# A change to a kernel

A Trainium2 kernel in raw Bass. Each change is traced through the code before it is run; then its result is given, and at the end why.

## The inputs

From the reference program:

~~~python
D_MODEL = 1024
BATCH = 1
SEQ = 256
DEPTH = 1
N_MIXERS = 4
EPS = 1e-6
CONV_WIDTH = 31
HGRN_EXPAND = 128
HGRN_HEADS = D_MODEL // HGRN_EXPAND
HGRN_CHUNK = 64
POOL_WINDOWS = (2, 4, 8, 16)
POOL_GROUPS = len(POOL_WINDOWS)
POOL_DIM = D_MODEL // POOL_GROUPS
SB_HEADS = 16
SB_HEAD_DIM = D_MODEL // SB_HEADS
SB_BLOCK = 128
MOE_GROUPS = 4
MOE_EXPERTS_PER_GROUP = 8
MOE_EXPERTS = MOE_GROUPS * MOE_EXPERTS_PER_GROUP
MOE_TOP_K = 2
MOE_HIDDEN = D_MODEL // 2
MOE_BLOCK = 128
DEPTH_2 = 2
N_A = DEPTH_2 // 2
N_B = DEPTH_2 - N_A
H_A = 16
NOPE_A = 64
ROPE_A = 32
V_A = 64
Q_LORA = 768
KV_LORA = 256
WIDTH_A = H_A * V_A
QBLOCK = 128
H_B = 16
HD_B = 64
WIDTH_B = H_B * HD_B
MOBA_BLOCK = 256
MOBA_TOPK = 3
QCHUNK = 8
THETA = 10000.0
LN_EPS = 1e-5
RMS_EPS = 1e-6
ALPHA = (2 * DEPTH_2) ** 0.25
BETA = (8 * DEPTH_2) ** (-0.25)
_drawn_inputs = setup_inputs
def setup_inputs(seed=0):
    out = dict(first_inputs(seed))
    for name, value in second_inputs(seed + 1).items():
        if name != "x":
            out[name + "_2"] = value
    return out
def setup_inputs(seed=0):
    import zlib
    import numpy as np
    out = dict(_drawn_inputs(seed))
    spreads = {}
    factors = {'ada_b': 3.007,
     'norm_mix_g': 5.403,
     'conv_b_in': 8.0,
     'conv_b_dw': 7.356,
     'conv_ln_g': 4.909,
     'conv_ln_b': 6.692,
     'moe_b_rg': 8.0,
     'moe_b_re': 8.0,
     'mla_q_norm_2': 8.0,
     'mla_kv_norm_2': 8.0}
    for name, (base, spread) in spreads.items():
        noise = np.random.default_rng([zlib.crc32(name.encode()), seed]).standard_normal(out[name].shape)
        drawn = base * np.exp(spread * noise) if base else spread * noise
        out[name] = __import__('jax').numpy.asarray(drawn.astype(out[name].dtype))
    for name, factor in factors.items():
        out[name] = (out[name] * factor).astype(out[name].dtype)
    return out
~~~

## The kernel

This version passes the check below. Parts that the changes do not touch are left out, as marked.

~~~python
from contextlib import ExitStack
import numpy as np
import concourse.bass as bass
from concourse import mybir
ALU = mybir.AluOpType
ACT = mybir.ActivationFunctionType
F32 = mybir.dt.float32
I32 = mybir.dt.int32
AX = mybir.AxisListType
P = 128
T = 256
NT = T // P
D = 1024
KD = D // P
TAPS = 31
EXPERTS = 32
GROUPS = 4
PER_GROUP = EXPERTS // GROUPS
CHOICES = GROUPS + EXPERTS
HIDDEN = 512
KF = HIDDEN // P
SLOTS_A = 2 * T
WIN = 64
PADDED = SLOTS_A + WIN
NOWHERE = SLOTS_A
BIG = 1e30
EPS = 1e-6
LN_EPS = 1e-5
ALPHA = 4 ** 0.25
HEADS = 16
NOPE, ROPE = 64, 32
QK = NOPE + ROPE
HD = 64
KQ = 768 // P
KKV = 256 // P
SCALE_A = QK ** -0.5
SCALE_B = HD ** -0.5
# ... lines 38 to 43 stand in the diff
LOOPS = EXPERTS // BODY - 1
PEELED = EXPERTS - LOOPS * BODY
FIRST = 3
PE_TAPS = (3, 3, 3, 3, 3, 3, 3, 5)
POOL_TAPS = (9, 9, 9, 9, 9, 9, 9, 8)
PRODUCTS = 3
SUMS = 3
LAST = KD - 1
PE_ORDER = (0, 1, 2, 3, 4, LAST, 5, 6)
DIAGS = 8
SPLIT = 704
PAIRS = HEADS // 2
COMBINED = (0, 1, 4, 5, 2, 3, 6, 7)
LATE = (29, 30, 31)
Y_SUMMED = 3
EARLY = 2
VALUE_PARTS = (3, 3, 3, 3, 2, 2, 0)
FILLED = 7
OUT_PARTS = {6: ((0, 0, 2),), 7: ((1, 0, 2),), 8: ((0, 2, 4), (1, 2, 4)), 9: ((0, 4, 6), (1, 4, 6))}
OUT_DONE = 6
C_IDENT, C_ONES = 0, P
TOK_GROUPS = ((0, 4), (4, 7), (7, 8))
R_STRICT, R_IOTA = 0, P
R_IOTA32 = R_IOTA
R_IOTA2 = P + SLOTS_A
R_COLS = 2 * P + SLOTS_A
A_MASK, A_COS, A_SIN = 0, T, 2 * T
A_COLS = 3 * T
B_COLS = 2 * T
# ... lines 73 to 81 left out
def two_blocks(nc, A, out):
    with ExitStack() as ctx:
# ... lines 84 to 86 left out
        def sem(name):
            if name not in sems:
                sems[name] = ctx.enter_context(nc.semaphore(name))
            return sems[name]
        R0 = RING * SLOT
        R = R0 + KD * T
        arena = sb("arena", [P, R + 13312])
        consts = sb("consts", [P, 2 * P])
        par = sb("par", [P, PAR])
        mod = sb("mod", [P, 48])
        der = sb("der", [P, 40])
        table = sb("table", [1, 4 * EXPERTS + 4], I32)
        ps = [ctx.enter_context(nc.psum_tensor(f"bank{i}", [P, 512], F32)) for i in range(8)]
        def area(off, k, n):
            return arena[:, off:off + k * n].rearrange("p (k n) -> p k n", k=k)
        ident = consts[:, C_IDENT:C_IDENT + P]
        ones = consts[:, C_ONES:C_ONES + P]
        def col(name, j=0):
            return par[:, COL[name] + j:COL[name] + j + 1]
        a1, a2 = der[:, 8:16], der[:, 16:24]
        own = der[:, 28:28 + 2 * NT * BODY].rearrange("p (b q) -> p b q", b=BODY)
        eps6, eps5 = der[:, 24:25], der[:, 25:26]
        xT = area(R0, KD, T)
        sq = area(R + 2048, KD, T)
        h = area(R + 4096, KD, T)
        u = area(R + 6144, KD, TAPS - 1 + T)
        y = area(R + 8432, KD, T)
        sg = area(R + 10480, 4, T)
        diag = area(R, DIAGS, P)
        cact = area(R + 12288, KD, 32)
        ada_rows = arena[:, R + 1024:R + 1536]
        pool_sum = area(R + 12544, SUMS, T)
        product = area(R + 11504, PRODUCTS, T)
        y_sum = sq[:, KD - 1, :]
# ... lines 121 to 133 stand in the diff
        squares, square_sums, std_tok, rstd_tok = (token_stats[:, 0:6].rearrange("p (t g) -> p t g", t=NT), token_stats[:, 8:10],
                                                   token_stats[:, 10:12], token_stats[:, 12:14])
        waste = area(R + 2048, NT, D)
        iota_down = arena[:, R + 1792:R + 1792 + EXPERTS]
        xg = area(R, KD, PADDED)
        xw = [area(R + 4608 + b * KD * WIN, KD, WIN) for b in range(BODY)]
        first_xw = arena[:, R + 4608:R + 4608 + 2 * KD * WIN].rearrange("p (e k n) -> p e k n", e=2, k=KD)
        hid = arena[0:WIN, R + 5632:R + 5632 + HIDDEN]
        extra = R + 6144
        weighted = [area(R + 10880 + b * NT * P, NT, P) for b in range(BODY)]
        y_e = arena[:, R + 11392:R + 11904]
# ... lines 145 to 151 stand in the diff
        gate = area(R + 2048, KD, T)
        v = area(R + 4096, NT, D)
        o = area(R + 6144, KD, T)
        sq2 = o
        x_raw = area(R + 8192, KD, T)
        eps_var = arena[:, R + 10240:R + 10240 + T]
        raw = area(R + 6144, 4, 2 * T)
        prob = area(R + 8192, 4, 3 * P)
        prob_t = area(R + 9728, 4, 3 * P)
        ac = arena[:, R + 11264:R + 11264 + A_COLS]
        std2 = arena[:, R + 12032:R + 12288]
        smin = area(R + 12288, 4, 2)
        ssum = area(R + 12296, 4, 2)
        srec = area(R + 12304, 4, 2)
        wrope = area(R + 12352, KD, ROPE)
        fold = arena[:, R + 12608:R + 12608 + ROPE]
        last_stats = arena[:, R + 12640:R + 12664]
        shift = arena[:, R + 12664:R + 12664 + NT]
        qb = area(QUERIES * SLOT, KD, T)
        kb = area(QUERIES * SLOT + 2048, KD, T)
        raw_b = area(KEYS * SLOT, KD, T)
        turned = area(KEYS * SLOT + 2048, KD, T)
        x_rows = area(R, NT, D)
        affine = area(KEYS * SLOT, 4, D)
        stats = area(R + 12312, NT, 20)
        def start_of(s):
            return extra if s == EXTRA else s * SLOT
        def slot(s, k=KD, n=512):
            return area(start_of(s), k, n)
# ... lines 181 to 200 left out
        for j in range(KD):
            plan(("proj1", j), j % 2)
        for g, banks in enumerate(((2, 3), (4, 7), (0, 0))):
# ... lines 204 to 260 left out
            if layer:
                plan("last", 2)
            for t in range(NT):
                for half in range(2):
                    if layer == 0:
                        plan(("back", t, half), 4 + 2 * t + half, readers=4)
        def may_fill(pe, name):
            b, _, before, _ = use[name]
            if before:
                pe.wait_ge(sem(f"bank{b}_read"), before)
            return ps[b]
        def filled(eng, name):
            b, n, _, _ = use[name]
            eng.wait_ge(sem(f"bank{b}_full"), n + 1)
            return ps[b]
        def full(name):
            return sem(f"bank{use[name][0]}_full")
        def read(name):
            return sem(f"bank{use[name][0]}_read")
        def moved(eng, name):
            b, _, _, after = use[name]
            eng.wait_ge(sem(f"bank{b}_read"), after)
        def partly_moved(eng, name, n):
            b, _, before, _ = use[name]
            eng.wait_ge(sem(f"bank{b}_read"), before + n)
        def adds_before(m):
            j = next(c for c in range(KD) if m < sum(POOL_TAPS[:c + 1]))
            return m - j if m > sum(POOL_TAPS[:j]) else m - j + 1
        def adds_through(j):
            return sum(POOL_TAPS[:j + 1]) - (j + 1)
# ... lines 291 to 304 stand in the diff
                chunk((kind, n), s, [(whole(s), A["w_glu"][n])], ("glu_g", 2 * n + 1))
            else:
                chunk((kind, n), s, [(whole(s), A["w_conv_out"][n])], ("proj1", 4 * n + 3))
        CHUNKS_A = len(chunks)
        loads = []
        for e in range(EXPERTS):
            loads += [("gate", e), ("up", e)] + ([("down", e - 1)] if e else [])
        loads.append(("down", EXPERTS - 1))
        MATRIX = {"gate": 0, "up": 1, "down": 2}
# ... lines 314 to 320 stand in the diff
                follows[name] = loads[n - RING - int(n > JOIN)]
                home[name] = home[follows[name]]
        back = [name for name in loads[-RING - 1:] if home[name] != EXTRA]
        assert [home[name] for name in back[RING_C:]] == [QUERIES, KEYS]
        def next_c():
            return home[back[(len(chunks) - CHUNKS_A) % RING_C]]
        for n in range(2):
            s = next_c()
            chunk(("cq", n), s, [(whole(s), A["w_cq"][n])], ("cq", 4 * n + 3))
        for n in range(2):
            s = next_c()
            chunk(("gate", 0, n), s, [(whole(s), A["w_gate_a"][n])], ("gate", 0, 4 * n + 3))
        s = next_c()
        chunk("ukv", s, [(whole(s), A["w_ukv"][0])], ("v1", 1, 1))
        for n in range(4):
            s = next_c()
            chunk(("uq", n), s, [(whole(s, KQ * 384), A["w_uq"][n])], ("qr", n))
        for n in range(2):
            s = next_c()
            chunk(("wo", 0, n), s, [(whole(s), A["w_out_a"][n])], ("out", 0, 1, n))
        for kind, w in (("kv", A["w_kv"]), ("in", A["w_in_b"])):
            for n in range(4):
                s = next_c()
                if n < 2:
                    last = ("raw", int(kind == "in"), 4 * n + 3)
                else:
                    last = ("v2", 1, n - 2) if kind == "kv" else ("gate", 1, 4 * n - 5)
                chunk((kind, n), s, [(whole(s), w[n])], last)
        for n in range(2):
            s = next_c()
            chunk(("wo", 1, n), s, [(whole(s), A["w_out_b"][n])], ("out", 1, 1, n))
        landed, place, count = {}, {}, [0] * (RING + 1)
        first_half, halves_landed = {}, [0] * (RING + 1)
        def in_halves(name):
            kind, e = follows.get(name, ("down", 0))
            return (kind != "down" and e < FIRST) or (name[0] != "down" and name[1] in LATE)
        for i, (name, s, parts, _) in enumerate(chunks):
            if i == CHUNKS_A:
                for of in loads:
                    count[home[of]] += 16
                    landed[of] = count[home[of]]
                    if in_halves(of):
                        halves_landed[home[of]] += 16
                        first_half[of] = halves_landed[home[of]]
            count[s] += 16 * len(parts)
            landed[name], place[name] = count[s], s
        assert {place["cq", 0], place["wo", 1, 1]}.isdisjoint({QUERIES, KEYS})
        def arrived(eng, name):
            eng.wait_ge(sem(f"slot{place[name]}"), landed[name])
            return place[name]
        gu_full, silu_done, hid_ready = sem("gate_up_full"), sem("silu_done"), sem("hidden_ready")
        t_full, t_moved = sem("turned_full"), sem("turned_moved")
        y_full, y_moved, win_ready = sem("down_full"), sem("down_moved"), sem("window_ready")
        GU_BANK, Y_BANK, T_BANK = ps[0], ps[1], ps[3]
        ACC = ps[4:8]
        C_T = BODY
        expert_w = [A["w_expert_gate"], A["w_expert_up"], A["w_expert_down"]]
        def overflow(eng):
            eng.wait_ge(sem("table_ready"), 1)
            most = eng.value_load(table[0:1, EXPERTS:EXPERTS + 1], min_val=0, max_val=T)
            return most > WIN
        S_P1, S_P2, S_W1, S_W2 = 1000, 1002, 1004, 1006
        block = ctx.enter_context(nc.Block())
        @block.sync
        def _(sp):
            def load(i):
                _, s, parts, _ = chunks[i]
                for dst, src in parts:
                    sp.dma_start(dst, src).then_inc(sem(f"slot{s}"), 16)
            sp.dma_start(par[:, :], A["vectors"]).then_inc(sem("par_in"), 16)
            sp.dma_start(consts[:, :], A["k_base"]).then_inc(sem("consts_in"), 16)
            sp.dma_start(arena[:, R0:R], A["x_columns"]).then_inc(sem("x_in"), 16)
            rows, at = SLOT // 4, place["glu", 0] * SLOT
            for i in range(4):
# ... lines 395 to 404 stand in the diff
            def load_matrix(name, lo=0, n=SLOT):
                kind, e = name
                s = home[name]
                src = expert_w[MATRIX[kind]][e:e + 1].rearrange("e p n -> p (e n)")
# ... lines 409 to 415 stand in the diff
                name = loads[n]
                if n == JOIN:
                    filled(sp, ("gather", 1, KD - 1))
                    load_matrix(name)
                    n += 1
                    continue
                before = follows[name]
                pair = loads[n:n + 2]
                if name[0] == "gate" and name[1] in LATE:
                    released(before)
                    released(follows[pair[1]])
                    for lo in (0, SLOT // 2):
                        for of in pair:
                            load_matrix(of, lo, SLOT // 2)
                    n += 2
                elif before[0] == "gate" and before[1] < FIRST:
                    sp.wait_ge(sem("gate_up_half"), before[1] + 1)
                    for of in pair:
                        load_matrix(of, 0, SLOT // 2)
                    released(before)
                    for of in pair:
                        load_matrix(of, SLOT // 2, SLOT // 2)
                    n += 2
                else:
                    released(before)
                    load_matrix(name)
                    n += 1
            with sp.If(overflow(sp)):
                sp.wait_ge(y_full, EXPERTS)
                with sp.Fori(0, EXPERTS) as e:
                    sp.wait_ge(sem("over_done"), e * 3 + 1)
                    for m in range(3):
                        sp.dma_start(whole(m), expert_w[m][bass.ds(e, 1)].rearrange("e p n -> p (e n)")) \
                            .then_inc(sem("over_in"), 16)
                sp.wait_ge(sem("over_done"), 3 * EXPERTS + 1)
            for i in range(CHUNKS_A, len(chunks)):
                n = i - CHUNKS_A
                s = chunks[i][1]
                if n >= RING_C:
                    filled(sp, chunks[i - RING_C][3])
                else:
                    released(back[n])
                load(i)
            sp.wait_ge(sem("turned"), 2 * KD)
            for layer in range(2):
                for at, name in ((0, "ln_g_2"), (1, "ln_b_2")):
                    sp.dma_start(affine[:, 2 * layer + at, :], A[name][layer:layer + 1, :].broadcast_to((P, D))) \
                        .then_inc(sem("affine_in"), 16)
            for t in range(NT):
                for side, lo, hi in (("left", 0, SPLIT), ("right", SPLIT, D)):
                    sp.wait_ge(sem(f"out_{side}"), t + 1)
                    sp.dma_start(out[0, t * P:(t + 1) * P, lo:hi], x_rows[:, t, lo:hi]) \
                        .then_inc(sem("out_done"), 16)
            sp.wait_ge(sem("out_done"), 16 * 2 * NT)
        @block.gpsimd
        def _(pool):
# ... lines 472 to 474 left out
            for c in range(KD):
                j = PE_ORDER[c]
                for w in range(PE_TAPS[j]):
                    if made >= DIAGS:
                        pool.wait_ge(sem("diag_used"), made - DIAGS + 1)
                    pool.tensor_scalar(diag[:, made % DIAGS, :], ident, col("conv_w_dw", w * KD + j), 0.0,
                                       ALU.mult, ALU.add).then_inc(sem("diag_ready"), 1)
                    made += 1
                total_ = pool_sum[:, c % SUMS, :]
                if c >= SUMS:
                    pool.wait_ge(sem("sums_used"), c - SUMS + 1)
                for i in range(1, POOL_TAPS[c]):
                    pool.wait_ge(sem("product_ready"), added + i + 1)
                    if i == 1:
                        left = product[:, added % PRODUCTS, :]
                    else:
                        pool.wait_ge(sem("pool_added"), added + i - 1 - c)
                        left = total_
                    pool.tensor_tensor(total_, left, product[:, (added + i) % PRODUCTS, :], ALU.add) \
                        .then_inc(sem("pool_added"), 1)
                added += POOL_TAPS[c]
                if c == Y_SUMMED:
                    moved(pool, ("conv", 0))
                    moved(pool, ("conv", 1))
                    pool.tensor_tensor(y_sum, y[:, 0, :], y[:, 1, :], ALU.add).then_inc(sem("y_summed"), 1)
                if c == Y_SUMMED + 1:
                    moved(pool, ("conv", 2))
                    pool.wait_ge(sem("y_summed"), 1)
                    pool.tensor_tensor(y_sum, y_sum, y[:, 2, :], ALU.add).then_inc(sem("y_summed"), 1)
# ... lines 504 to 513 stand in the diff
                pool.tensor_copy(own[:, b, :].unsqueeze(2), ranks[:, :, bass.ds(e, 1)]).then_inc(sem("own_ready"), 1)
# ... lines 515 to 521 stand in the diff
                ranks = small[:, 0:P].rearrange("p (q e) -> p q e", q=2 * NT)
# ... lines 523 to 529 stand in the diff
            first_window(1)
            for half in range(2):
                for j in range(KD):
                    moved(pool, ("gather", half, j))
            with pool.Fori(1, LOOPS) as it:
                for b in range(BODY):
                    pool.wait_ge(t_full, it * BODY + (b + 1))
                    window(it * BODY + b, 0, b, win_ready)
            for b in range(PEELED):
                pool.wait_ge(t_full, LOOPS * BODY + b + 1)
                window(LOOPS * BODY + b, 0, b, win_ready)
            pool.sem_inc(sem("over_done"), 1)
            with pool.If(overflow(pool)):
                pool.wait_ge(sem("combined"), 1)
                with pool.Fori(0, EXPERTS) as e:
                    pool.wait_ge(sem("over_in"), e * 48 + 48)
                    for r in range(1, 4):
                        pool.wait_ge(sem("over_done"), e * 3 + r)
                        window(e, r, 0, sem("over_window"))
            added = [0]
            def add_squares(ready, base, first, n):
                for k in range(1, n):
                    pool.wait_ge(sem(ready), base + k + 1)
                    if added[0]:
                        pool.wait_ge(sem("squares_added"), added[0])
                    pool.tensor_tensor(sq2[:, first, :], sq2[:, first, :], sq2[:, first + k, :], ALU.add) \
                        .then_inc(sem("squares_added"), 1)
                    added[0] += 1
            add_squares("squared3", 0, 0, KD)
            add_squares("squared5", 0, 0, KQ)
# ... lines 560 to 608 left out
        def _(act):
# ... lines 610 to 647 left out
                    act.activation(product[:, m % PRODUCTS, :], u[:, j, w:w + T], ACT.Copy,
                                   scale=col("conv_w_dw", w * KD + j)).then_inc(sem("product_ready"), 1)
                    made[0] += 1
            sigmoid(0)
            for j in range(KD):
                before = 4 if j < KD - 1 else 2
                products(j, 0, before)
                if j < KD - 1:
                    sigmoid(j + 1)
                else:
                    ada_row(4, 0, 2)
                products(j, before, POOL_TAPS[j])
                if j >= 2 and j < KD - 1:
                    convolved(j - 2)
            convolved(5)
            ada_row(6, 2, 2)
            convolved(6)
            act.wait_ge(sem("sums_used"), KD)
            bank = ps[use["late"][0]]
            act.activation(y[:, LAST, :], bank[:, 0:T], ACT.Copy).then_inc(read("late"), 1)
            act.activation(std[:, 0:1], eps6, ACT.Sqrt)
            for j in range(KD):
                act.wait_ge(sem("centred1"), j + 1)
                act.activation(sq[:, j, :], y[:, j, :], ACT.Square).then_inc(sem("squared1"), 1)
            norm_std("var1", D, eps6)
            for j in range(KD):
                act.wait_ge(sem("normed1"), j + 1)
                act.activation(h[:, j, :], y[:, j, :], ACT.Silu, bias=col("conv_ln_b", j)) \
                    .then_inc(sem("act_ready"), 1)
# ... lines 677 to 683 stand in the diff
                lo, hi = TOK_GROUPS[g]
                bank = filled(eng, ("tok", 1 if g == 2 else t, g))
                at = t * P if g == 2 else 0
                return bank[:, at:at + (hi - lo) * P]
            for g in range(3):
                if g == 1:
                    act.activation(std_tok[:, 0:1], eps6, ACT.Sqrt)
                for t in range(NT):
                    bank = tok_bank(act, t, g)
                    act.activation(waste[:, t, TOK_GROUPS[g][0] * P:TOK_GROUPS[g][1] * P], bank, ACT.Square,
                                   accum_out=squares[:, t, g:g + 1]).then_inc(sem("squares_ready"), 1)
            act.wait_ge(sem("square_sums"), 1)
            act.activation(std_tok, square_sums, ACT.Sqrt, bias=eps6, scale=1.0 / D).then_inc(sem("std_tok"), 1)
            act.wait_ge(sem("rstd_tok"), 1)
            for g in range(3):
                lo, hi = TOK_GROUPS[g]
                for t in range(NT):
                    bank = tok_bank(act, t, g)
                    act.activation(h2_tok[:, t, lo * P:hi * P], bank, ACT.Copy, scale=rstd_tok[:, t:t + 1]) \
                        .then_inc(sem("tok_moved"), 1)
            ada_row(10, 2, 2)
            act.wait_ge(sem("group_shifted"), 1)
            act.activation(small[:, 80:88], small[:, 80:88], ACT.Exp).then_inc(sem("group_exp"), 1)
            act.wait_ge(sem("pair_shifted"), 1)
            act.activation(small[:, 88:90], small[:, 88:90], ACT.Exp).then_inc(sem("pair_exp"), 1)
            for j in range(KD):
                name = ("first", j)
                bank = filled(act, name)
                act.activation(first_xw[:, :, j, :], bank[:, 0:2 * WIN].rearrange("p (e n) -> p e n", e=2), ACT.Identity,
# ... lines 713 to 754 left out
            act.dma_start(ac, A["k_mla"]).then_inc(sem("mla_in"), 16)
            act.dma_start(arena[:, R + 12352:R + 12352 + KD * ROPE], A["w_rope"][0]).then_inc(sem("wrope_in"), 16)
# ... lines 757 to 850 left out
            act.dma_start(ac[:, A_COS:A_COS + B_COLS], A["k_moba"]).then_inc(sem("moba_in"), 16)
# ... lines 852 to 869 left out
        def _(pe):
# ... lines 871 to 878 left out
            def project(name, w, lo, m, rhs, k0=0, n=T, at=0, part=0, tiles=KD, done=True, ready=None,
                        order=range(KD)):
                bank = ps[use[name][0]]
                for i, k in enumerate(order[0:tiles]):
# ... lines 883 to 913 left out
            def keep_busy(bank, n):
                for _ in range(n):
# ... lines 916 to 1011 left out
            def proj1(j):
                w = slot(arrived(pe, ("proj1", j // 4)))
                may_fill(pe, ("proj1", j))
                project(("proj1", j), w, (j % 4) * P, P, h,
                        ready=(lambda k: pe.wait_ge(sem("act_ready"), k + 1)) if j == 0 else None)
            def token_major(g):
                lo, hi = TOK_GROUPS[g]
                for t in range(NT):
                    bank = may_fill(pe, ("tok", t, g)) if g < 2 or t == 0 else ps[use["tok", t, g][0]]
                    at = t * P if g == 2 else 0
                    for j in range(lo, hi):
                        moved(pe, ("proj1", j))
# ... lines 1024 to 1027 left out
            def logits(first, last):
                bank = may_fill(pe, "logit_rows") if first == 0 else ps[use["logit_rows"][0]]
                pe.wait_ge(sem("wr2_ready"), 1)
                for k in range(first, last):
                    moved(pe, ("proj1", k))
                    mm = pe.matmul(bank[0:CHOICES, 0:T], wr2[:, k, :], xT[:, k, :], start=(k == 0), stop=(k == KD - 1))
                if last == KD:
                    mm.then_inc(full("logit_rows"), 1)
            for j in range(4):
                proj1(j)
            ada_columns(8, 0, 2, 2 * P)
            proj1(4)
            token_major(0)
            proj1(5)
            pe.wait_ge(sem("router_in"), 32)
            bank = may_fill(pe, "shift_row")
            for k in range(KD):
                pe.matmul(bank[0:1, 0:CHOICES], mod[:, 24 + k:25 + k], wr[:, k, :], start=(k == 0), stop=False)
            pe.matmul(bank[0:1, 0:CHOICES], ones[0:1, 0:1], brow, start=False, stop=True) \
                .then_inc(full("shift_row"), 1)
            proj1(6)
            bank = may_fill(pe, "shift_all")
            moved(pe, "shift_row")
            pe.matmul(bank[:, 0:CHOICES], ones[0:1, :], shift_row, start=True, stop=True).then_inc(full("shift_all"), 1)
            logits(0, 4)
            proj1(7)
            logits(4, 7)
            token_major(1)
            token_major(2)
            logits(7, KD)
            bank = may_fill(pe, "logit")
            moved(pe, "logit_rows")
            for t in range(NT):
                mm = pe.transpose(bank[:, t * 64:t * 64 + CHOICES], logit_rows[:, t * P:(t + 1) * P],
                                  ident[0:CHOICES, 0:CHOICES])
            mm.then_inc(full("logit"), 1)
            bank = may_fill(pe, "rank")
            ada(10, 2)
            keep_busy(bank, 1)
# ... lines 1067 to 1073 stand in the diff
                      skip_group_check=True)
            pe.matmul(bank[:, EXPERTS:2 * EXPERTS], ones, picked[0], start=False, stop=True,
                      skip_group_check=True).then_inc(full("rank"), 1)
            bank = may_fill(pe, "count")
            for t in range(NT):
                mm = pe.matmul(bank[:, 0:EXPERTS], ones, picked[t], start=(t == 0), stop=(t == NT - 1))
            mm.then_inc(full("count"), 1)
            for j in range(KD):
                name = ("first", j)
                bank = may_fill(pe, name)
                if j == 0:
                    pe.wait_ge(sem("tok_moved"), 2 * len(TOK_GROUPS))
                    keep_busy(bank, 1)
                for t in range(NT):
                    pe.wait_ge(sem("first_sel"), t + 1)
                    mm = pe.matmul(bank[:, 0:2 * WIN], h2_tok[:, t, j * P:(j + 1) * P], first_sel[:, t, :],
                                   start=(t == 0), stop=(t == NT - 1))
                mm.then_inc(full(name), 1)
            def gather(half):
                for j in range(KD):
                    name = ("gather", half, j)
                    bank = may_fill(pe, name)
                    for t in range(NT):
                        pe.wait_ge(sem("sel_ready"), t + 1)
                        mm = pe.matmul(bank[:, 0:T], h2_tok[:, t, j * P:(j + 1) * P],
                                       sel[:, t, half * T:(half + 1) * T], start=(t == 0), stop=(t == NT - 1))
                    mm.then_inc(full(name), 1)
            pe.wait_ge(sem("bank0_read"), BEFORE_EXPERTS[0])
            def gate_up(b, wu, wg, ready=None, ks=range(KD)):
                for k in ks:
# ... lines 1104 to 1109 left out
            def turn(b):
                for t in range(NT):
                    lo = KF * WIN + t * P
                    pe.transpose(T_BANK[:, lo:lo + P], weighted[b][:, t, :], ident)
# ... lines 1114 to 1132 left out
            def landed_first(name):
                if name in first_half:
                    pe.wait_ge(sem(f"half{home[name]}"), first_half[name])
                else:
                    landed_whole(name)
            def landed_whole(name):
                pe.wait_ge(sem(f"slot{home[name]}"), landed[name])
            def begin(e, b, first=False):
# ... lines 1141 to 1143 left out
                for kind in ("gate", "up"):
                    landed_first((kind, e))
                wu, wg = slot(home["up", e]), slot(home["gate", e])
# ... lines 1147 to 1154 left out
                for kind in ("gate", "up"):
                    if (kind, e) in first_half:
                        landed_whole((kind, e))
                gate_up(b, wu, wg, ready, range(KD // 2, KD)).then_inc(gu_full, 1)
            def finish(e, b, second=False, third=False):
# ... lines 1160 to 1169 left out
                w = slot(home[name], KF, D)
# ... lines 1171 to 1208 left out
            for n in range(2):
                w = slot(arrived(pe, ("cq", n)))
                for j in range(4 * n, 4 * n + 4):
                    may_fill(pe, ("cq", j))
                    project(("cq", j), w, (j % 4) * P, P, x_raw,
                            ready=(lambda k: pe.wait_ge(sem("x_raw"), k + 1)) if j == 0 else None,
                            order=COMBINED if j == 0 else range(KD))
# ... lines 1216 to 1409 left out
            for n, kind in enumerate(("kv", "in")):
                for j in range(KD):
                    if j % 4 == 0:
                        w = slot(arrived(pe, (kind, j // 4)))
# ... lines 1414 to 1418 left out
                if n == 0:
                    w = slot(arrived(pe, (kind, 2)))
# ... lines 1421 to 1427 left out
                    arrived(pe, (kind, 3))
                else:
                    for j in range(KD):
                        if j % 4 == 0:
                            w = slot(arrived(pe, (kind, 2 + j // 4)))
# ... lines 1433 to 1444 left out
        def _(dve):
            steps = [0]
            def then(ins):
                steps[0] += 1
                ins.then_inc(sem("vector_step"), 1)
# ... lines 1450 to 1505 left out
            def tap(j, i):
                to, w, side = ps[use[("conv", j)][0]][:, 0:T], PE_TAPS[j] + POOL_TAPS[j] + i, j % 2
                done = sem("tap_odd" if side else "tap_even")
                if i == 0:
# ... lines 1510 to 1513 left out
                    ins = dve.tensor_scalar(to, u[:, j, w:w + T], col("conv_w_dw", w * KD + j), col("conv_b_dw", j),
                                            ALU.mult, ALU.add)
                else:
                    dve.wait_ge(done, taps_done[side])
                    ins = dve.scalar_tensor_tensor(out=to, in0=u[:, j, w:w + T], scalar=col("conv_w_dw", w * KD + j),
                                                   in1=to, op0=ALU.mult, op1=ALU.add)
                if w == TAPS - 1:
                    ins.then_inc(sem("chain_odd" if side else "chain_even"), 1)
                else:
                    ins.then_inc(done, 1)
# ... lines 1524 to 1542 left out
                moved(dve, ("conv", j))
                dve.scalar_tensor_tensor(out=y[:, j, :], in0=bank[:, 0:T], scalar=-1.0 / D, in1=y[:, j, :],
                                         op0=ALU.mult, op1=ALU.add).then_inc(sem("centred1"), 1)
            modulation(6)
            dve.wait_ge(sem("centred1"), KD)
            rstd = rstd_of("var1")
            for j in range(KD):
                dve.scalar_tensor_tensor(out=y[:, j, :], in0=y[:, j, :], scalar=col("conv_ln_g", j), in1=rstd,
                                         op0=ALU.mult, op1=ALU.mult).then_inc(sem("normed1"), 1)
            for j in range(KD):
                bank = filled(dve, ("proj1", j))
                dve.scalar_tensor_tensor(out=xT[:, j, :], in0=bank[:, 0:T], scalar=mod[:, 16 + j:17 + j],
                                         in1=xT[:, j, :], op0=ALU.mult, op1=ALU.add) \
                    .then_inc(read(("proj1", j)), 1)
                if j == 4:
                    modulation(8)
                    then(dve.scalar_tensor_tensor(out=a2, in0=mod[:, 32:40], scalar=1.0,
                                                  in1=par[:, COL["norm_ffn_g"]:COL["norm_ffn_g"] + 8],
                                                  op0=ALU.add, op1=ALU.mult))
                    dve.wait_ge(sem("router_in"), 32)
                    dve.tensor_tensor(wr2, wr, a2.unsqueeze(2).broadcast_to((P, KD, CHOICES)), ALU.mult) \
                        .then_inc(sem("wr2_ready"), 1)
                if j == 5:
                    bank = filled(dve, "shift_row")
                    dve.tensor_copy(shift_row, bank[0:1, 0:CHOICES]).then_inc(read("shift_row"), 1)
                if j == 6:
                    bank = filled(dve, "shift_all")
                    dve.tensor_copy(shift_all, bank[:, 0:CHOICES]).then_inc(read("shift_all"), 1)
            def tmp(at, n, e):
                return small[:, at:at + n * e].rearrange("p (t e) -> p t e", t=n)
# ... lines 1573 to 1579 stand in the diff
            dve.wait_ge(sem("squares_ready"), 2 * len(TOK_GROUPS))
            dve.tensor_reduce(square_sums, squares, AX.X, ALU.add).then_inc(sem("square_sums"), 1)
            dve.wait_ge(sem("std_tok"), 1)
            dve.reciprocal(rstd_tok, std_tok).then_inc(sem("rstd_tok"), 1)
            dve.wait_ge(sem("rstd_tok"), 1)
            bank = filled(dve, "logit")
            moved(dve, "shift_all")
            dve.wait_ge(sem("iota_down"), 1)
            logit = tmp(0, NT, CHOICES)
            for t in range(NT):
                ins = dve.scalar_tensor_tensor(out=logit[:, t, :], in0=bank[:, t * 64:t * 64 + CHOICES],
                                               scalar=rstd_tok[:, t:t + 1], in1=shift_all, op0=ALU.mult, op1=ALU.add)
                if t == 0:
                    ins.then_inc(sem("first_logit"), 1)
            ins.then_inc(read("logit"), 1)
            dve.wait_ge(sem("first_logit"), 1)
            moved(dve, "logit")
            gmax, m1, m2, mn = small[:, 72:74], small[:, 74:76], small[:, 76:78], small[:, 78:80]
            def first_max(values, n, most, cand, picked):
                then(dve.tensor_reduce(most, values, AX.X, ALU.max))
                for t in range(NT):
                    ins = dve.scalar_tensor_tensor(out=cand[:, t, :], in0=values[:, t, :], scalar=most[:, t:t + 1],
                                                   in1=iota_down[:, 0:n], op0=ALU.is_equal, op1=ALU.mult)
                    if t < NT - 1:
                        ins.then_inc(sem("first_half"), 1)
                        first[0] += 1
                then(ins)
                dve.wait_ge(sem("first_half"), first[0])
                then(dve.tensor_reduce(mn, cand, AX.X, ALU.min))
                then(dve.tensor_tensor(picked, cand, wide(mn, n), ALU.is_equal))
# ... lines 1610 to 1612 left out
            glog, elog = logit[:, :, 0:GROUPS], logit[:, :, GROUPS:CHOICES]
# ... lines 1614 to 1630 left out
            iota = rc[:, R_IOTA:R_IOTA + SLOTS_A]
# ... lines 1632 to 1693 left out
            dve.tensor_copy(table[0:1, :], row).then_inc(sem("table_ready"), 1)
# ... lines 1695 to 1794 left out
            def query_add(g, b, first, last):
                q, turn = raw[:, b, 0:T], raw[:, b, T:2 * T]
                dve.wait_ge(sem("q_cos"), g + 1)
                for c in range(first, last):
                    part = slice(ROPE * c, ROPE * (c + 1))
                    ins = dve.tensor_tensor(qh[NOPE:QK, 4 * g + c, :], q[part], turn[part], ALU.add)
                if last == 4:
                    ins.then_inc(sem("q_ready"), 1)
# ... lines 1803 to 1862 left out
            def residual(name, x, parts):
# ... lines 1864 to 1868 left out
                for at, part in parts:
                    ins = dve.bn_stats(at, x[:, part])
                then(ins)
# ... lines 1872 to 1922 left out
            for n in range(2):
                for j in range(KD):
# ... lines 1925 to 1927 left out
                    for lo in range(0, P, half_hd):
                        to = lo + half_hd if lo % HD == 0 else lo - half_hd
                        ins = dve.tensor_tensor(turned[to:to + half_hd, j, :], bank[lo:lo + half_hd, 0:T],
                                                ac[lo:lo + half_hd, A_SIN:A_SIN + T], ALU.mult)
                        if lo < P - half_hd:
                            steps[0] += 1
                            ins.then_inc(sem("vector_step"), 1)
                    ins.then_inc(read(name), 1)
# ... lines 1936 to 1946 left out
def laid_out(a):
    vectors = [a[name].reshape(-1, P).T for name, _ in VECTORS]
# ... lines 1949 to 1953 left out
    out = {
# ... lines 1955 to 1957 left out
        "w_router": tiles(np.concatenate([a["moe_w_rg"][0], a["moe_w_re"][0]], 1), CHOICES),
# ... lines 1959 to 1973 left out
    for name in ("gate", "up", "down"):
        w = a["moe_w_" + name][0]
        out["w_expert_" + name] = w.reshape(EXPERTS, -1, P, w.shape[2]).transpose(0, 2, 1, 3) \
            .reshape(EXPERTS, P, SLOT)
    return {name: np.ascontiguousarray(v) for name, v in out.items()}
def shape_constants():
# ... lines 1980 to 1999 left out
    return {"k_base": base, "k_route": route, "k_mla": mla, "k_moba": moba}
def kernel(**inputs):
# ... lines 2002 to 2004 left out
    arrays, A = {}, {}
# ... lines 2006 to 2008 left out
    for name, a in given.items():
        arrays[f"in_{name}"] = a
        A[name] = nc.dram_tensor(f"in_{name}", a.shape, mybir.dt.from_np(a.dtype), kind="ExternalInput").ap()
    out = nc.dram_tensor("out_0", (1, T, D), F32, kind="ExternalOutput").ap()
    two_blocks(nc, A, out)
    r = run_bass_kernel_spmd(nc, [arrays], core_ids=[0])
    return r.results[0]["out_0"]
~~~

## The check

Each version is built for the chip and then run in the instruction-level simulator with its race detector on. The run must end, and the outputs must be finite and agree with the reference within bounds. A version can fail by a data race, a semaphore race, a deadlock, NaN or inf, wrong values, a read of memory that it has not written, or a refusal by the build. The simulator fills memory that was never written with NaN and refuses most reads of bytes that still belong to an earlier tile.

## Change 1, to the kernel above

~~~diff
--- before.py
+++ after.py
@@ -38,6 +38,7 @@
 SLOT = 4096
 RING = 10
 EXTRA, JOIN = RING, 14
+EARLY_EXTRA, EARLY_AT = ("proj1", 1), 5
 RING_C = 8
 SCRATCH = 256
 BODY = 2
@@ -121,13 +122,14 @@
         std = arena[:, R + 1536:R + 1536 + T]
         h2_tok = area(R + 6432, NT, D)
         sel = area(R + 8480, NT, SLOTS_A)
-        rc = arena[:, R + 9600:R + 9600 + R_COLS]
+        rc = arena[:, R:R + R_IOTA2]
+        iota2 = arena[:, R + 10240:R + 10240 + P]
         small = arena[:, R + 10368:R + 11392]
         wr_in = arena[:, R + 11392:R + 11392 + KD * CHOICES]
         wr = wr_in.rearrange("p (k n) -> p k n", k=KD)
         brow = arena[0:1, R + 11392 + KD * CHOICES:R + 11392 + (KD + 1) * CHOICES]
         logit_rows = small[0:CHOICES, 640:640 + T]
-        wr2 = area(R + 6144, KD, CHOICES)
+        wr2 = area(R + 12944, KD, CHOICES)
         first_sel = area(R + 11392, NT, 2 * WIN)
         shift_row, shift_all = small[0:1, 940:940 + CHOICES], small[:, 900:900 + CHOICES]
         token_stats = arena[:, R + 12928:R + 12944]
@@ -145,7 +147,7 @@
         turned_e = [arena[:, R + 11904 + b * 512:R + 12416 + b * 512] for b in range(BODY)]
         hid_t = [a[:, 0:KF * WIN].rearrange("p (f n) -> p f n", f=KF) for a in turned_e]
         comb = [a[:, KF * WIN:512] for a in turned_e]
-        QUERIES, KEYS = 4, 5
+        QUERIES, KEYS = 3, 4
         qh = area(QUERIES * SLOT, HEADS, T)
         kh = area(KEYS * SLOT, HEADS, T)
         cq = area(R, KQ + KKV, T)
@@ -291,14 +293,19 @@
         def rows_of(i):
             return arena[:, R + 4608:R + 5120] if i == 10 else ada_rows
         def whole(s, n=SLOT):
-            return arena[:, s * SLOT:s * SLOT + n]
+            return arena[:, start_of(s):start_of(s) + n]
         chunks = []
         def chunk(name, s, parts, last):
             chunks.append((name, s, parts, last))
         order = [("ada", i) for i in range(4)] + [("glu", i) for i in range(4)] \
             + [("ada", i) for i in range(4, 10)] + [("proj1", 0), ("proj1", 1), ("ada", 10), ("ada", 11)]
-        for i, (kind, n) in enumerate(order):
-            s = i % RING
+        ring_chunks = []
+        for kind, n in order:
+            if (kind, n) == EARLY_EXTRA:
+                s = EXTRA
+            else:
+                s = len(ring_chunks) % RING
+                ring_chunks.append((kind, n))
             if kind == "ada":
                 chunk((kind, n), s, [(whole(s), A["w_ada"][n])], ("ada", n if n < 4 else n - n % 2))
             elif kind == "glu":
@@ -314,7 +321,7 @@
         home, follows = {}, {}
         for n, name in enumerate(loads):
             if n < RING:
-                home[name] = (CHUNKS_A + n) % RING
+                home[name] = (len(ring_chunks) + n) % RING
             elif n == JOIN:
                 home[name] = EXTRA
             else:
@@ -395,10 +402,13 @@
                 load(i)
                 sp.dma_start(arena[:, at + rows * i:at + rows * (i + 1)], A["w_glu"][0][:, rows * i:rows * (i + 1)]) \
                     .then_inc(sem(f"glu_rows{i}" if i < 3 else f"slot{place['glu', 0]}"), 16)
-            for i in range(5, CHUNKS_A):
+            index = {name: i for i, (name, _, _, _) in enumerate(chunks)}
+            def read_by(i):
+                filled(sp, chunks[index[ring_chunks[i]]][3])
+            for i in range(5, len(ring_chunks)):
                 if i >= RING:
-                    filled(sp, chunks[i - RING][3])
-                load(i)
+                    read_by(i - RING)
+                load(index[ring_chunks[i]])
             def released(name):
                 kind, e = name
                 sp.wait_ge(y_full if kind == "down" else gu_full, e + 1)
@@ -409,7 +419,10 @@
                 sp.dma_start(arena[:, start_of(s) + lo:start_of(s) + lo + n], src[:, lo:lo + n]) \
                     .then_inc(sem(f"slot{s}" if lo + n == SLOT else f"half{s}"), 16)
             for n in range(RING):
-                filled(sp, chunks[CHUNKS_A - RING + n][3])
+                if n == EARLY_AT:
+                    sp.wait_ge(sem("act_ready"), KD)
+                    load(index[EARLY_EXTRA])
+                read_by(len(ring_chunks) - RING + n)
                 load_matrix(loads[n])
             n = RING
             while n < len(loads):
@@ -504,10 +517,9 @@
             pool.wait_ge(sem("diag_used"), made)
             pool.wait_ge(sem("pool_added"), adds_through(LAST))
             filled(pool, ("proj1", KD - 1))
-            pool.wait_ge(sem("squares_ready"), 2 * len(TOK_GROUPS))
+            pool.wait_ge(sem("table_ready"), 1)
             pool.memset(xg[:, :, SLOTS_A:PADDED], 0.0).then_inc(sem("pad_ready"), 1)
             pool.wait_ge(sem("pad_ready"), 1)
-            pool.wait_ge(sem("table_ready"), 1)
             def window(e, r, b, ready):
                 place = e if r == 0 else e + (4 + EXPERTS * r)
                 ranks = small[:, P * r:P * (r + 1)].rearrange("p (q e) -> p q e", q=2 * NT)
@@ -515,7 +527,7 @@
                 pool.wait_ge(sem("own_ready"), e + 1 if r == 0 else e * 3 + (EXPERTS + r))
                 at = pool.value_load(table[0:1, bass.ds(place, 1)], min_val=0, max_val=SLOTS_A)
                 for t in range(NT):
-                    pool.tensor_scalar(weighted[b][:, t, :], rc[:, R_IOTA2:R_IOTA2 + P], own[:, b, t:t + 1],
+                    pool.tensor_scalar(weighted[b][:, t, :], iota2, own[:, b, t:t + 1],
                                              own[:, b, NT + t:NT + t + 1], ALU.is_equal, ALU.mult)
                 pool.tensor_copy(xw[b], xg[:, :, bass.ds(at, WIN)]).then_inc(ready, 1)
             def first_window(e):
@@ -523,7 +535,7 @@
                 pool.tensor_copy(own[:, e, :].unsqueeze(2), ranks[:, :, e:e + 1]).then_inc(sem("own_ready"), 1)
                 pool.wait_ge(sem("own_ready"), e + 1)
                 for t in range(NT):
-                    ins = pool.tensor_scalar(weighted[e][:, t, :], rc[:, R_IOTA2:R_IOTA2 + P], own[:, e, t:t + 1],
+                    ins = pool.tensor_scalar(weighted[e][:, t, :], iota2, own[:, e, t:t + 1],
                                              own[:, e, NT + t:NT + t + 1], ALU.is_equal, ALU.mult)
                 ins.then_inc(win_ready, 1)
             first_window(0)
@@ -677,7 +689,8 @@
             filled(act, ("mod", 4))
             ada_row(8, 0, 2)
             act.wait_ge(sem("act_ready"), KD)
-            act.dma_start(rc, A["k_route"]).then_inc(sem("route_in"), 16)
+            act.dma_start(rc, A["k_route"][:, 0:R_IOTA2]).then_inc(sem("route_in"), 16)
+            act.dma_start(iota2, A["k_route"][:, R_IOTA2:R_COLS]).then_inc(sem("route_in"), 16)
             act.dma_start(brow, A["router_bias"]).then_inc(sem("router_in"), 16)
             act.dma_start(wr_in, A["w_router"][0]).then_inc(sem("router_in"), 16)
             def tok_bank(eng, t, g):
@@ -1067,7 +1080,7 @@
             ada_columns(10, 2, 2, 2 * P)
             keep_busy(bank, 1)
             pe.wait_ge(sem("chosen"), 1)
-            pe.wait_ge(sem("route_in"), 16)
+            pe.wait_ge(sem("route_in"), 32)
             strict = rc[:, R_STRICT:R_STRICT + P]
             picked = [small[:, 384 + EXPERTS * t:384 + EXPERTS * (t + 1)] for t in range(NT)]
             pe.matmul(bank[:, 0:2 * EXPERTS], strict, small[:, 384:384 + 2 * EXPERTS], start=True, stop=False,
@@ -1573,7 +1586,7 @@
             def wide(a, n):
                 return a.unsqueeze(2).broadcast_to((P, NT, n))
             iota32 = rc[:, R_IOTA32:R_IOTA32 + EXPERTS]
-            dve.wait_ge(sem("route_in"), 16)
+            dve.wait_ge(sem("route_in"), 32)
             dve.tensor_scalar(iota_down, iota32, -2.0 * EXPERTS, None, ALU.add).then_inc(sem("iota_down"), 1)
             bank = filled(dve, "logit_rows")
             dve.tensor_copy(logit_rows, bank[0:CHOICES, 0:T]).then_inc(read("logit_rows"), 1)
~~~

### Trace

**Step 1. Hunks in order.**
- Constants: `EARLY_EXTRA = ("proj1", 1)`, `EARLY_AT = 5`.
- Areas: `rc` moves from R+9600 to R..R+640. `iota2` is R+10240..R+10368. `wr2` moves from R+6144 to R+12944..R+13232.
- `QUERIES, KEYS` go from 4, 5 to 3, 4.
- `whole` uses `start_of`. `ring_chunks` omits `("proj1", 1)`, which goes to slot EXTRA.
- `home` of the first ten expert loads uses `len(ring_chunks)`.
- SP: `index`, `read_by`, the ring loop, and the early load after `act_ready`.
- Pool: `table_ready` replaces `squares_ready` before the pad memset. Both window functions read `iota2`.
- ACT: two route DMAs. PE and DVE wait `route_in` for 32.

**Step 2. Ring numbers.** `order` holds 4+4+6+2+2 = 18 names, so CHUNKS_A = 18 and `ring_chunks` has 17. Ring index 14 is `("proj1", 0)` in slot 4, 15 is `("ada", 10)` in slot 5, 16 is `("ada", 11)` in slot 6. The chunk indices of the last two are 16 and 17, and `load(index[ring_chunks[i]])` maps them. Chunks 0 to 4 keep their indices, so the unrolled loads before `range(5, ...)` stay correct. At i = 10, `read_by(0)` frees slot 0; at i = 16, `read_by(6)` frees slot 6. Each load waits for the former tenant of its own slot.

**Step 3. Expert loads.** `home` is (17+n) % 10: n = 0 gives 7, n = 3 gives 0, n = 9 gives 6. `read_by(7+n)` names ring 7 (slot 7), ring 10 (slot 0) and ring 16 (slot 6). These match. Every ring home is one less, modulo 10, than with 18, and `follows` carries the shift on. The asserted pair 4, 5 therefore becomes 3, 4, which is the new `QUERIES, KEYS`. The overflow path loads `whole(m)` for m = 0, 1, 2, still clear of 3 and 4.

**Step 4. Semaphore of the extra slot.** `count` has RING+1 = 11 entries. `("proj1", 1)` sets `slot10` to 16, and the JOIN load (`("gate", 5)`, n = 14) makes it 32. Could both increments be in flight together? JOIN waits `filled(sp, ("gather", 1, KD - 1))`; PE issues that after `proj1(4)`, whose `arrived` waited for 16. The two increments are ordered. `in_halves` is false for JOIN: it has no `follows` entry and 5 is not in LATE.

**Step 5. Does the early wait deadlock?** Before n = 5, SP waits on glu_g 7, ada 4 twice and ada 6 twice. The ada banks feed modulations before the Silu: `modulation(6)` precedes `rstd_of("var1")`. All ring chunks, ada 8 to 11 and proj1 0 included, have been issued by then. At n = 5 SP waits `act_ready` 8, which ACT raises in the Silu loop with no need of proj1 1. `proj1(4)` follows. At n = 8 the ada 10 wait needs chunks already loaded. No cycle appears.

**Step 6. Bytes under the early load, R+6144..R+10240.** `u` spans R+6144..R+8432 and `y` R+8432..R+10480. The last readers of `y` printed are the eight Silus, each raising `act_ready`; a wait for 8 covers them all. Readers of `u` feed the conv banks, which precede `centred1` and `normed1`. `h` ends at R+6144. The former `wr2` and the first 640 columns of `rc` lay in this range and have moved; `iota2` begins where the slot ends.

**Step 7. Who overwrites those weights?** `h2_tok` (R+6432..R+8480) is written after `rstd_tok`. That needs all six `squares_ready`, including the g = 2 token bank, whose matmul waits `moved(pe, ("proj1", 7))`. The last projection has then read its weights. `sel` (R+8480..R+9504) is built from routing values downstream of `filled(dve, "logit")`, later still in PE order. The Trainium skill's TensorE page states that matmuls complete in program order.

**Step 8. `wr2` at its new place.** `pool_sum` covers R+12544..R+13312, so they overlap. ACT waits `sums_used` for KD before producing the last `y`; `centred1`, `normed1` and the Silu follow, and DVE writes `wr2` after `filled` of proj1 4. The sums are consumed. `token_stats` ends at R+12944 exactly; `turned_e` ends at R+12928. The end, R+13232, is inside the arena. Readers still wait `wr2_ready`.

**Step 9. `rc` at R.** `diag` occupied R..R+1024. The DMAs issue after ACT's `act_ready` 8, downstream of every conv bank, so the diagonals have been read. `ada_rows` starts at R+1024. `k_route` columns 0:640 and 640:768 fit the two destinations, and `iota2` is the same address as the old `rc[:, R_IOTA2:]`. Two DMAs give 32; both printed waits ask for the full 32, which the DMA page of the Trainium skill requires before all data counts as landed. Pool waits `table_ready`, which DVE raises after its own wait for 32, so `iota2` is ordered for Pool.

**Step 10. `rc` against `xg`.** `xg` is R..R+4608, so pads lie at R+576j+512. Pad j = 0, R+512..R+576, lies inside iota (R+128..R+640). Can the memset land before iota is last read? It now waits `table_ready`, raised on DVE at a line after `iota` is bound. The lines building `first_sel` and `sel` are left out; whether any iota read follows the table copy cannot be seen. Gather writes to `xg` follow PE matmuls that wait `sel_ready` 1 and 2, hence follow both selections. `strict` is read by the rank matmul, ahead of every gather in PE order.

**Step 11. The removed wait.** Pads j = 3 to 6 fall in `waste` (j = 4 is R+2816). The old `squares_ready` wait ordered ACT's writes there. DVE waits `squares_ready` 6 long before `table_ready`, so the new wait implies it. Pad j = 7 (R+4544..R+4608) is in `h`, covered by `filled(pool, ("proj1", KD - 1))`.

**Step 12. Weighing.** No printed line gives a cycle, uncovered read or wrong slot. The riskiest new access is the pad memset over iota, closed as far as printed by `pool.wait_ge(sem("table_ready"), 1)`; an iota read after the table copy would make it a data race. Next is the early DMA over `u` and `y`, closed by `sp.wait_ge(sem("act_ready"), KD)`. The forecast is a pass, with a data race as the leading alternative.

Verdict before the run: it passes the check (chance of passing: 80 in 100).

### Result

The version passed the check. It also gave the right result on a Trainium2 chip.

## Why change 1 passed

A near version failed with a data race:

~~~text
RaceCondition: Single-core race (core 0)
WRITE(arena) without proper synchronization with prior op WRITE(arena) which is Activation instruction #126, but this WRITE is only synchronized with Activation instructions through #125. The current op is SDMA packets on HWDGE queue of SP (qSPDynamicHW) engines 0,1,2,3,4,5,6,7,8,9,10,11,12,13,14,15 (#28 on engine 0).
Prior Instruction I-1368 : ACT Activation wait:S[bank6_full]>=5 out=[dt.float32@arena_set+44032:[[56320, 128], [1, 256]]] in=[dt.float32@bank6_set:[[512, 128], [1, 256]], 0, 1, 0] func=ActivationFunctionType.Copy  update:S[bank6_read]++1
[cut]
~~~

From that version to this one:

~~~diff
--- before.py
+++ after.py
@@ -294,5 +294,5 @@
             return arena[:, R + 4608:R + 5120] if i == 10 else ada_rows
         def whole(s, n=SLOT):
-            return arena[:, s * SLOT:s * SLOT + n]
+            return arena[:, start_of(s):start_of(s) + n]
         chunks = []
         def chunk(name, s, parts, last):
~~~

The riskiest place is where the early load of `("proj1", 1)` lands. Its slot is EXTRA = 10, outside the ring. The code's `start_of(s)` returns `extra` for it, so `whole` writes R+6144 to R+10240, and `slot`, which also uses `start_of`, reads the weights there.

Those bytes held `u`, most of `y`, and formerly `wr2` and part of `rc`. The last two have moved. `sp.wait_ge(sem("act_ready"), KD)` puts the load behind all eight Silu reads of `y`; the reads of `u` come earlier in that chain.

The near version used `s * SLOT`. R0 is RING * SLOT = 40960 and R is 43008, so its load covered 40960 to 45056: all of `xT`, then R to R+2048. The message names an earlier ACT Copy into arena offset 44032, which is R+1024, the start of `ada_rows`; the Copy is 256 columns wide. The load was ordered only through ACT #125, and the Copy is #126. The Copy is likely `ada_row(8, 0, 2)`, which stands after the Silu loop and so is not covered by the `act_ready` wait.

The deciding rule comes from the message: overlapping writes need an order. The addresses come from the code. Beyond the race, the near version would have overwritten `xT` and left `slot` reading bytes the load never filled (not run).

The trace in hindsight. The forecast was right. Step 6 decided it: it put the load on R+6144 to R+10240 and closed it with `act_ready` at 8. It did not quote `start_of` or ask where the old `whole` would send slot 10, which is the point the near version tests.

Step 5's "ada 8, which PE reaches after `proj1(3)`" rests on left-out lines and is wrong: the print shows only `ada_columns(8, 0, 2, 2 * P)` there, not the matmul that fills that bank, which PE issues before `proj1(0)`. Step 10 left open an iota read after the table copy; the run reported no race there. Step 11 passed over pads 1 and 2, at R+1088 and R+1664, in `ada_rows` and `std`; the run showed no fault there either.

To carry over. When a load is moved to a slot outside a ring, compute the address that the writing helper and the reading helper each give for that slot index, then check that the wait before the load covers every earlier user of exactly those bytes.
